# Two transformer layers, mixed attention, and a product-key expert feed-forward

A Trainium2 kernel in Tile, and a series of changes to it. Each change is traced through the code, then its result is given.

The kernel runs two mixer-and-MLP layers, then memory cross attention and sparse attention, then a product-key feed-forward with 128 expert blocks. `Stream` keeps a ring of weight tiles split into high and low parts, and `unit` issues three matmuls per chunk into PSUM banks of the tags `mm` and `acc`. Large activations share eleven slots of tag `act`. Short closures wait in `pending` and `later` and are called by `flush` and `run_later`, for example inside a following `unit`, while generators in `bgq` and `fillq` put side work between units. The tile framework derives semaphore waits from the tile accesses in the order in which the code issues them.

## The inputs

The reference program's inputs, by name, type and shape:

~~~text
x: float32 [1, 256, 1024]
c: float32 [1, 1024]
w_ada: float32 [2, 1024, 6144]
b_ada: float32 [2, 6144]
g_pre_mix: float32 [2, 1024]
g_post_mix: float32 [2, 1024]
g_pre_mlp: float32 [2, 1024]
g_post_mlp: float32 [2, 1024]
w_in: float32 [2, 1024, 4096]
w_conv_m: float32 [2, 4, 1024]
b_conv_m: float32 [2, 1024]
w_q: float32 [2, 4, 256, 256]
w_k: float32 [2, 4, 256, 256]
w_v: float32 [2, 4, 256, 256]
w_gates: float32 [2, 3072, 8]
b_gates: float32 [2, 8]
g_mh: float32 [2, 1024]
w_dw: float32 [2, 31, 1024]
b_dw: float32 [2, 1024]
g_cn: float32 [2, 1024]
b_cn: float32 [2, 1024]
w_out: float32 [2, 2048, 1024]
w_ff1: float32 [2, 1024, 4096]
w_ff2: float32 [2, 4096, 1024]
mem_2: float32 [1, 256, 1024]
rel_bias_2: float32 [32, 16]
g_mix_2: float32 [1, 1024]
w_in_2: float32 [1, 1024, 6704]
w_pool_grp_2: float32 [1, 4, 128, 128]
pool_scale_2: float32 [1, 512]
w_pool_out_2: float32 [1, 512, 1024]
w_cmp_k_2: float32 [1, 2048, 64]
w_cmp_v_2: float32 [1, 2048, 64]
pe_k_2: float32 [1, 32, 64]
pe_v_2: float32 [1, 32, 64]
w_nsa_out_2: float32 [1, 1024, 1024]
g_mem_2: float32 [1, 1024]
w_mem_kv_2: float32 [1, 1024, 1024]
w_x_out_2: float32 [1, 512, 1024]
w_o_2: float32 [1, 1024, 1024]
g_ffn_2: float32 [1, 1024]
w_peer_q_2: float32 [1, 1024, 2048]
peer_sub_keys_2: float32 [1, 8, 2, 128, 128]
peer_u_2: float32 [1, 16384, 1024]
peer_v_2: float32 [1, 16384, 1024]
g_final_2: float32 [1024]
~~~

## The kernel

This version passes the check below. Parts that the changes do not touch are left out, as marked.

~~~python
import math
from contextlib import ExitStack
import concourse.bass as bass
import concourse.tile as tile
from concourse import mybir
from concourse._compat import with_exitstack
F32 = mybir.dt.float32
F32R = mybir.dt.float32r
U32 = mybir.dt.uint32
AF = mybir.ActivationFunctionType
OP = mybir.AluOpType
PSUM = bass.MemoryType.PSUM
P = 128
T = 256
D = 1024
KC = 8
L1 = 2
N_B = 101
STORE = 72
EPS = 1e-6
COLS = {}
NCOL = 0
# ... lines 23 to 31 left out
CONST = {}
NCONST = 0
# ... lines 34 to 36 left out
class Stream:
    RAW, HI, LO = 4, 4, 3
    def __init__(self, nc, pool):
        self.nc, self.pool = nc, pool
        self.units = []
        self.n_dma = self.n_hi = self.n_lo = self.n_use = 0
        self.raw, self.hi, self.lo = {}, {}, {}
        self.sub = nc.vector
    def add(self, ap):
        self.units.append(ap)
    def pump(self):
        nc, n = self.nc, len(self.units)
        while True:
            moved = False
            while self.n_dma < n and self.n_dma < self.n_lo + self.RAW:
                t = self.pool.tile([P, KC, P], F32, name="wraw", tag="wraw", bufs=self.RAW)
# ... lines 53 to 57 left out
            if i < self.n_dma and i < self.n_use + self.HI:
                self.hi[i] = self.pool.tile([P, KC, P], F32R, name="whi", tag="whi", bufs=self.HI)
# ... lines 60 to 63 left out
            if i < self.n_hi and i < self.n_use + self.LO:
                self.lo[i] = self.pool.tile([P, KC, P], F32R, name="wlo", tag="wlo", bufs=self.LO)
# ... lines 66 to 69 left out
            if not moved:
                break
    def next(self):
        self.pump()
        i = self.n_use
        assert i < self.n_lo
        self.n_use += 1
        return self.hi.pop(i), self.lo.pop(i)
@with_exitstack
def build(ctx: ExitStack, tc: tile.TileContext, A, out, stop=None):
    nc = tc.nc
    ctx.enter_context(tc.manual_schedule())
    const = ctx.enter_context(tc.tile_pool(name="const", bufs=1))
    wp = ctx.enter_context(tc.tile_pool(name="wp", bufs=1))
    act = ctx.enter_context(tc.tile_pool(name="act", bufs=11))
    sm = ctx.enter_context(tc.tile_pool(name="sm", bufs=2))
    ps = ctx.enter_context(tc.tile_pool(name="ps", bufs=1, space=PSUM))
    dram = ctx.enter_context(tc.tile_pool(name="dram", bufs=1, space=bass.MemoryType.DRAM))
    b1_stack = ExitStack()
    b1 = b1_stack.enter_context(tc.tile_pool(name="b1", bufs=1))
    def big(name, shape=(P, KC, T), dt=F32):
        return act.tile(list(shape), dt, name=name, tag="act")
    def small(name, n=T, bufs=2):
        return sm.tile([P, n], F32, name=name, tag=name, bufs=bufs)
    def mm_bank():
        return ps.tile([P, 512], F32, name="mm", tag="mm", bufs=2)
    def aux_bank():
        return ps.tile([P, 512], F32, name="aux", tag="aux", bufs=2)
    def acc_bank():
        return ps.tile([P, 512], F32, name="acc", tag="acc", bufs=4)
    mm = nc.tensor.matmul
    sc = nc.scalar
    ve = nc.vector
    cols = const.tile([P, NCOL], F32, name="cols")
    nc.sync.dma_start(cols, A["cols"])
    def col(name, l=None, i=0, n=1):
        o, w = COLS[(name, l)] if l is not None else COLS[name]
        return cols[:, o + i:o + i + n]
    x = const.tile([P, KC, T], F32, name="x")
    nc.sync.dma_start(x, A["xT"])
    cst = const.tile([P, NCONST], F32, name="cst")
    nc.sync.dma_start(cst, A["cst"])
    def cc(name, i=0, n=None):
        o, w = CONST[name]
        return cst[:, o + i:o + i + (n or w)]
    ident = cc("ident")
    eps = const.tile([P, 1], F32, name="eps")
    nc.gpsimd.memset(eps, EPS)
    ones = {}
    for d in (1, 128, 256):
        ones[d] = const.tile([P, P], F32, name=f"ones{d}")
        nc.gpsimd.memset(ones[d], 1.0 / d)
    table = [None]
    def tab(name):
        if table[0] != name:
            sc.preload_act_table_set(name)
            table[0] = name
    LNEXP, SILU, EXP = "natural_log_exp_and_others", "silu_and_others", "exp_and_others"
    pending = []
    def flush():
        while pending:
            pending.pop(0)()
    def split_chunk(src, hi, lo):
        sc.copy(hi, src)
        pending.append(lambda: ve.tensor_tensor(out=lo, in0=src, in1=hi.bitcast(F32), op=OP.subtract))
    later = []
    def run_later():
        while later:
            later.pop(0)()
    bgq, fillq = [], []
    def step(q, n):
        while n > 0 and q:
            try:
                next(q[0])
                n -= 1
            except StopIteration:
                q.pop(0)
    def bg(n):
        step(bgq, n)
    credit = [0.0]
    def pace(budget):
        credit[0] += budget
        while bgq and credit[0] > 0:
            try:
                credit[0] -= next(bgq[0]) or 1.0
            except StopIteration:
                bgq.pop(0)
        if not bgq:
            credit[0] = 0.0
    def fill(n):
        step(fillq, n)
    def finish(g):
        for _ in g:
            pass
    ws = Stream(nc, wp)
    def three(o, hi, lo, rhs, start, stop):
        xh, xl = rhs
        mm(o, hi, xh, start=start, stop=False)
        mm(o, hi, xl, start=False, stop=False)
        mm(o, lo, xh, start=False, stop=stop)
    def unit(rhs, o, start, stop):
        flush()
        hi, lo = ws.next()
        for k in range(KC):
            three(o, hi[:, k, :], lo[:, k, :], rhs[k], start and k == 0, stop and k == KC - 1)
            if k == 3:
                run_later()
    def unit_pair(rhs, outs):
        flush()
        w = [ws.next() for _ in outs]
        for k in range(KC):
            for o, (hi, lo) in zip(outs, w):
                three(o, hi[:, k, :], lo[:, k, :], rhs[k], k == 0, k == KC - 1)
            if k == 3:
                run_later()
    def pairs(hi, lo):
        return [(hi[:, k, :], lo[:, k, :]) for k in range(KC)]
    def sum_acc(o, sq, k):
        mm(o[:, :T], ones[1], sq, start=k == 0, stop=k == KC - 1)
    def rstd_of(o):
        r = small("rs_r")
        tab(LNEXP)
        sc.activation(r, o[:, :T], AF.Ln, bias=eps, scale=1.0 / D)
        sc.activation(r, r, AF.Exp, scale=-0.5)
        return r
    def sumsq(src):
        o = aux_bank()
        for k in range(KC):
            q = small("sq", bufs=2)
            sc.activation(q, src[:, k, :], AF.Square)
            sum_acc(o, q, k)
        return o
    def modulated(src, o, scale, shift):
        r = rstd_of(o)
        hi, lo = big("h_h", dt=F32R), big("h_l", dt=F32R)
        for k in range(KC):
            t = small("ta", bufs=3)
            ve.tensor_tensor(out=t, in0=src[:, k, :], in1=r, op=OP.mult)
            h = small("tb", bufs=3)
            sc.activation(h, t, AF.Identity, bias=0.0 if shift is None else shift[:, k:k + 1],
                          scale=scale[:, k:k + 1])
            flush()
            split_chunk(h, hi[:, k, :], lo[:, k, :])
        fill(2)
        return pairs(hi, lo)
    def premod(l, g, isc):
        s = b1.tile([P, KC], F32, name="premod", tag="premod", bufs=2)
        ve.scalar_tensor_tensor(out=s, in0=mods[l][:, isc * 8:isc * 8 + 8], scalar=1.0, in1=col(g, l, n=8),
                                op0=OP.add, op1=OP.mult)
        return s
    def gated(l, g, igt):
        s = b1.tile([P, KC], F32, name="gated", tag="gated", bufs=2)
        ve.tensor_tensor(out=s, in0=mods[l][:, igt * 8:igt * 8 + 8], in1=col(g, l, n=8), op=OP.mult)
        return s
    def evict_y(o, y, k, gcol, so):
        q = small("sq", bufs=2)
        sc.activation(q, o, AF.Square)
        sc.activation(y[:, k, :], o, AF.Identity, scale=gcol[:, k:k + 1])
        later.append(lambda: sum_acc(so, q, k))
    def residual(y, so):
        run_later()
        r = rstd_of(so)
        fill(2)
        o = aux_bank()
        for k in range(KC):
            t = small("ta", bufs=3)
            ve.tensor_tensor(out=t, in0=y[:, k, :], in1=r, op=OP.mult)
            ve.tensor_tensor(out=x[:, k, :], in0=x[:, k, :], in1=t, op=OP.add)
            q = small("sq", bufs=2)
            sc.activation(q, x[:, k, :], AF.Square)
            sum_acc(o, q, k)
            if k % 2:
                fill(1)
        return o
    tab(SILU)
    csil = const.tile([P, KC], F32, name="csil")
    sc.activation(csil, col("c", n=8), AF.Silu)
    crep = const.tile([P, KC, 32], F32, name="crep")
    ve.tensor_copy(crep, csil[:, :, None].to_broadcast([P, KC, 32]))
    mods = [const.tile([P, 48], F32, name=f"mod{l}") for l in range(L1)]
    def ada(l, third, bank, ahead, eng):
        wt = {}
        def load(kc):
            if kc < KC:
                wt[kc] = big("wada", (P, 4, 512))
                eng.dma_start(wt[kc], A["w_ada"][l, kc * P:(kc + 1) * P, third * 2048:(third + 1) * 2048])
        for kc in range(ahead):
            load(kc)
        yield
        o = bank()
        for kc in range(KC):
            w = wt.pop(kc)
            for g in range(4):
                mm(o[32 * g:32 * g + 32, :], crep[:, kc, :], w[:, g, :], start=kc == 0, stop=kc == KC - 1,
                   tile_position=(0, 32 * g))
            load(kc + ahead)
            yield
        row = b1.tile([P, 512], F32, name="wide", tag="wide", bufs=3)
        sc.copy(row, o)
        yield
        tr = bank()
        for b in range(4):
            nc.tensor.transpose(tr[:, b * P:(b + 1) * P], row[:, b * P:(b + 1) * P], ident)
        m = mods[l][:, third * 16:(third + 1) * 16]
        src = tr.rearrange("p (b g r) -> p g b r", b=4, g=4)[:, :, :, 0]
        ve.tensor_tensor(out=m.rearrange("p (g b) -> p g b", b=4), in0=src,
                         in1=col("b_ada", l, third * 16, 16).rearrange("p (g b) -> p g b", b=4), op=OP.add)
        yield
    rvd = dram.tile([16, 384], F32, name="rvd")
    def bias_rows():
        relx = b1.tile([33, 16], F32, name="relx")
        nc.gpsimd.memset(relx[32:33, :], -1e30)
        nc.sync.dma_start(relx[0:32, :], A["rel"])
        oh = b1.tile([P, 512], F32, name="wide", tag="wide", bufs=3)[0:33, 0:384]
        nc.sync.dma_start(oh, A["buckets"])
        o = aux_bank()
        mm(o[0:16, 0:384], relx, oh, start=True, stop=True)
        rv = b1.tile([P, 512], F32, name="wide", tag="wide", bufs=3)[0:16, 0:384]
        ve.tensor_copy(rv, o[0:16, 0:384])
        nc.gpsimd.dma_start(rvd, rv)
    memo = {}
    def memory_prep():
        mt = big("mem")
        nc.gpsimd.dma_start(mt, A["memT"])
        yield
        o = aux_bank()
        for k in range(KC):
            q = small("sq", bufs=2)
            sc.activation(q, mt[:, k, :], AF.Square)
            later.append(lambda q=q, k=k: sum_acc(o, q, k))
            if k % 2:
                yield
        run_later()
        r = rstd_of(o)
        hi, lo = big("mem_h", dt=F32R), big("mem_l", dt=F32R)
        yield
        for k in range(KC):
            t = small("tb", bufs=3)
            ve.scalar_tensor_tensor(out=t, in0=mt[:, k, :], scalar=col("g_mem_2", i=k), in1=r, op0=OP.mult, op1=OP.mult)
            flush()
            split_chunk(t, hi[:, k, :], lo[:, k, :])
            if k % 2:
                yield
        memo["h"] = pairs(hi, lo)
        memo["kv"] = big("mkv", (P, 2, 4, T))
        yield
    def memory_keys():
        for c in range(4):
            o = mm_bank()
            hi, lo = ws.next()
            for k in range(KC):
                three(o[:, :T], hi[:, k, :], lo[:, k, :], memo["h"][k], k == 0, k == KC - 1)
                if k % 2:
                    yield
            sc.copy(memo["kv"][:, 0, c, :], o[:, :T])
    def memory_values():
        outs = [mm_bank(), mm_bank()]
        for _ in token_major(memo["h"], outs, 4, 512):
            yield
        for s in range(2):
            sc.copy(memo["kv"][:, 1, 2 * s:2 * s + 2, :].rearrange("p a b -> p (a b)"), outs[s])
    def token_major(rhs, outs, n_units, n):
        per = 1024 // n
        for u in range(n_units):
            hi, lo = ws.next()
            h2 = hi.rearrange("p a b -> p (a b)")
            l2 = lo.rearrange("p a b -> p (a b)")
# ... lines 337 to 365 left out
    cvd = [dram.tile([D, 288], F32, name=f"cvd{l}") for l in range(L1)]
    def layer(l, xo):
        h = modulated(x, xo, premod(l, "g_pre_mix", 1), mods[l][:, 0:8])
        tab(SILU)
        wg = b1.tile([P, 24, 32], F32, name="wg", tag="wg", bufs=1)
# ... lines 371 to 377 left out
        def conv_load(c):
            if c >= KC:
                return
            r = b1.tile([P, 4, 284], F32, name="cwin", tag="cwin", bufs=2)
# ... lines 382 to 386 left out
            t = b1.tile([P, 32, 32], F32, name="ctap", tag="ctap", bufs=2)
# ... lines 388 to 401 left out
        def conv_norm(c2):
# ... lines 403 to 406 left out
            sq = b1.tile([P, 512], F32, name="wide", tag="wide", bufs=3)
# ... lines 408 to 410 left out
            s2 = b1.tile([P, 512], F32, name="wide", tag="wide", bufs=3)
# ... lines 412 to 416 left out
        for c in range(KC):
# ... lines 418 to 427 left out
            ap = b1.tile([P, 288], F32, name="apad", tag="apad", bufs=2)
# ... lines 429 to 449 left out
        for c in range(KC):
            o = mm_bank()
            unit(h, o[:, :T], True, True)
            xm = xms[c] = b1.tile([P, 3 + T], F32, name="xm", tag="xm", bufs=3)
# ... lines 454 to 460 left out
        hg = b1.tile([P, KC], F32, name="hg", tag="hg", bufs=2)
# ... lines 462 to 478 left out
        vsum = b1.tile([P, 2, 4], F32, name="vsum", tag="vsum", bufs=1)
# ... lines 480 to 563 left out
        negm = b1.tile([P, 512], F32, name="wide", tag="wide", bufs=3)[:, 0:384]
        ve.tensor_scalar(negm[:, 0:T], mx, -1.0, None, op0=OP.mult)
        ve.tensor_scalar(negm[:, T:], mx[:, P:], -1.0, None, op0=OP.mult)
        rc = b1.tile([P, 2, 4], F32, name="rc", tag="rc", bufs=1)
        ve.tensor_copy(rc, rT[:, 0:T].rearrange("p (s h r) -> p s h r", s=2, h=4)[:, :, :, 0])
        ve.tensor_tensor(out=emt, in0=bcum, in1=mx, op=OP.add)
        nv = b1.tile([P, 2, 4], F32, name="nv", tag="nv", bufs=1)
# ... lines 571 to 573 left out
        def weights(hd):
            wb = mm_bank()
            mm(wb[:, 0:384], cc("sel_b", hd * P, P), negm, start=True, stop=True)
            w = b1.tile([P, 384], F32, name="mw", tag="mw", bufs=2)
            tab(LNEXP)
            sc.activation(w[:, 0:T], wb[:, 0:T], AF.Exp, bias=rc[:, 0, hd:hd + 1])
            sc.activation(w[:, T:], wb[:, T:384], AF.Exp, bias=rc[:, 1, hd:hd + 1])
            for o in (0, T):
                nc.gpsimd.affine_select(w[:, o:o + P], w[:, o:o + P], pattern=[[1, P]], compare_op=OP.is_ge,
                                        fill=0.0, base=0, channel_multiplier=-1)
            wts.append(w)
# ... lines 585 to 588 left out
        for hd in range(4):
            for s in range(2):
                ve.tensor_scalar(v[:, s, hd, :], v[:, s, hd, :], nv[:, s, hd:hd + 1], None, op0=OP.add)
            sw = b1.tile([P, 384], F32, name="msw", tag="msw", bufs=2)
# ... lines 593 to 605 left out
            sq = b1.tile([P, 512], F32, name="wide", tag="wide", bufs=3)
# ... lines 607 to 620 left out
        sc.activation(vv, vv, AF.Exp, scale=-0.5)
        bg(4)
        hmh, hml = big("hm_h", dt=F32R), big("hm_l", dt=F32R)
        for hd in range(4):
            o = acc_bank()
            mm(o[:, 0:T], cc("sel_b", hd * P, P), vv, start=True, stop=True)
            for e in range(2):
                c = hd * 2 + e
                ve.tensor_tensor(out=nsb[:, c, :], in0=nsb[:, c, :], in1=o[:, 0:T], op=OP.mult)
                flush()
                split_chunk(nsb[:, c, :], hmh[:, c, :], hml[:, c, :])
            bg(1)
        bg(10000)
        ah, al = big("a_h", dt=F32R), big("a_l", dt=F32R)
        hm = pairs(hmh, hml)
        accs = [acc_bank() for _ in range(4)]
        yo = [accs[m // 2][:, (m % 2) * T:(m % 2 + 1) * T] for m in range(KC)]
        tab(SILU)
        if l == 1 and stop is None:
            bgq.append(memory_prep())
        for m in range(KC):
            unit(hm, yo[m], m % 2 == 0, False)
            sc.activation(cv[:, m, :], cv[:, m, :], AF.Silu, bias=col("b_cn", l, m), scale=col("g_cn", l, m))
            split_chunk(cv[:, m, :], ah[:, m, :], al[:, m, :])
            bg(1)
        if l == 0:
            fillq.append(ada(1, 0, mm_bank, 4, nc.gpsimd))
            fill(1)
        elif stop is None:
            fillq.append(memory_keys())
        gc = gated(l, "g_post_mix", 2)
        y = big("y")
        so = aux_bank()
        for m in range(KC):
            unit(pairs(ah, al), yo[m], False, m % 2 == 1)
            bg(1)
            if m % 2:
                evict_y(yo[m - 1], y, m - 1, gc, so)
                evict_y(yo[m], y, m, gc, so)
        bg(1000)
        xo = residual(y, so)
        h = modulated(x, xo, premod(l, "g_pre_mlp", 4), mods[l][:, 24:32])
        fill(1000)
        accs = [acc_bank() for _ in range(4)]
        yo = [accs[m // 2][:, (m % 2) * T:(m % 2 + 1) * T] for m in range(KC)]
        gc = gated(l, "g_post_mlp", 5)
        so = None
        fs = []
        def square(c, o, fh, fl):
            r = small("ta", bufs=3)
            sc.activation(r, o, AF.Relu)
            f = small("tb", bufs=3)
            sc.activation(f, r, AF.Square)
            split_chunk(f, fh[:, c, :], fl[:, c, :])
        for kg in range(4):
            fh, fl = big("f_h", dt=F32R), big("f_l", dt=F32R)
            for c in range(KC):
                if kg == 0 and c < 2:
                    if c == 0:
                        o2 = [mm_bank()[:, :T] for _ in range(2)]
# ... lines 681 to 694 left out
            for m in range(KC):
                unit(pairs(fh, fl), yo[m], kg == 0 and m % 2 == 0, kg == 3 and m % 2 == 1)
                if kg == 3 and m % 2:
                    evict_y(yo[m - 1], y, m - 1, gc, so)
                    evict_y(yo[m], y, m, gc, so)
        return residual(y, so)
    bias_rows()
    if stop is None or stop < 2:
        finish(ada(0, 0, mm_bank, 8, nc.sync))
        xo = sumsq(x)
        for l in range(L1):
            xo = layer(l, xo)
# ... lines 707 to 709 left out
    else:
        xo = sumsq(x)
    b1_stack.close()
    if stop is not None and stop < 2:
        nc.sync.dma_start(out, x)
        return
    if stop is not None:
        finish(memory_prep())
        flush()
        finish(memory_keys())
        finish(memory_values())
    wk_stack = ctx.enter_context(ExitStack())
    wk = wk_stack.enter_context(tc.tile_pool(name="wk", bufs=1))
    wcmp = big("wcmp", (P, 2, 16, 64))
    nc.sync.dma_start(wcmp, A["wcmp"])
    pe = wk.tile([P, 2, 16], F32, name="pe")
    nc.sync.dma_start(pe, A["pe"])
    wgrp = wk.tile([P, 4, P], F32, name="wgrp")
    nc.sync.dma_start(wgrp, A["wgrp"])
    src = rvd[:, :]
    tzs = []
    for g2 in range(2):
        tz = big("tz", (P, KC, T))
        nc.sync.dma_start(tz, bass.AP(tensor=src.tensor, offset=src.offset + g2 * 8 * 384,
                                      ap=[[1, P], [384, 8], [1, T]]))
        tzs.append(tz)
    kcz = wk.tile([P, 4, 32], F32, name="kcz")
    nc.gpsimd.memset(kcz, 0.0)
    vcx = wk.tile([P, 2, 4, 32], F32, name="vcx")
    nc.gpsimd.memset(vcx, 0.0)
    vcr = wk.tile([P, 4, 4, 64], F32, name="vcr")
    nc.gpsimd.memset(vcr, 0.0)
    tcm = wk.tile([P, 2, 16, 32], F32, name="tcm")
    nc.gpsimd.memset(tcm, -1e30)
    up = wk.tile([P, 16 + T], F32, name="up")
    nc.gpsimd.memset(up[:, 0:16], 0.0)
# ... lines 746 to 750 left out
    def tokens(i, outs):
        tok = wk.tile([P, 4, T], F32, name="tok", tag="st", bufs=2)
# ... lines 753 to 757 left out
        blk = wk.tile([P, 16, 4, 15], F32, name="blk", tag="pt", bufs=2)
# ... lines 759 to 776 left out
    def spread_vc():
        tr = aux_bank()
        for gp in range(2):
            nc.tensor.transpose(tr[:, gp * P:(gp + 1) * P], vcx[:, gp].rearrange("p a b -> p (a b)"), ident)
        for r in range(4):
            b = slice(32 * r, 32 * r + 32)
            ve.tensor_copy(vcr[b, r].rearrange("p a b -> p (a b)"), tr[b, 0:T])
# ... lines 784 to 791 left out
    bgs = wk.tile([P, 2, 3, 16], F32, name="bgs")
# ... lines 793 to 796 left out
    def spread_gates():
        tr = aux_bank()
        for t in range(2):
            nc.tensor.transpose(tr[:, t * P:(t + 1) * P], bgT[:, t * P:(t + 1) * P], ident)
        ve.tensor_scalar(bgs.rearrange("p t b h -> p t (b h)"),
                         tr[:, 0:T].rearrange("p (t n) -> p t n", t=2)[:, :, 0:48], 1.0, 0.5, op0=OP.add,
                         op1=OP.mult)
        ve.tensor_scalar(bgs[:, 0, 0, :], bgs[:, 0, 0, :], cc("has"), None, op0=OP.mult)
    later.append(spread_gates)
    later.append(lambda: compress(1, blk_v))
    q = big("q")
    for c in range(KC):
# ... lines 809 to 811 left out
        if c == 0:
            later.append(spread_vc)
        if c == 1:
            for g2 in range(2):
                ve.tensor_copy(tcm[:, 1, g2 * 8:g2 * 8 + 8, 0:15], tzs[g2][:, :, 224::-16])
                ve.tensor_copy(tcm[:, 0, g2 * 8:g2 * 8 + 8, 0:7], tzs[g2][:, :, 96::-16])
    qx = big("qx", (P, 4, T))
    pct = wk.tile([P, 4, T], F32, name="pct")
    def cmp_steps(g):
        gp = g // 2
        o = aux_bank()
        for r in range(4):
            mm(o[32 * r:32 * r + 32, 0:T], kcz[:, g, :], q[:, gp * 4 + r, :], start=True, stop=True,
               tile_position=(0, 32 * r))
        s = small("tb", bufs=3)
        sc.copy(s, o[:, 0:T])
        yield
        tr = aux_bank()
        for t in range(2):
            nc.tensor.transpose(tr[:, t * P:(t + 1) * P], s[:, t * P:(t + 1) * P], ident)
        p = wk.tile([P, 2, 4, 32], F32, name="pc", tag="pc", bufs=2)
        p3 = p.rearrange("p t r c -> p (t r) c")
        ve.tensor_tensor(out=p.rearrange("p t r c -> p t (r c)"), in0=tr[:, 0:T].rearrange("p (t n) -> p t n", t=2),
                         in1=tcm[:, :, 4 * g:4 * g + 4, :].rearrange("p t r c -> p t (r c)"), op=OP.add)
        m = wk.tile([P, 2, 4], F32, name="cm", tag="cm", bufs=2)
        m2 = m.rearrange("p t r -> p (t r)")
        ve.tensor_reduce(m2, p3, axis=mybir.AxisListType.X, op=OP.max)
        ve.tensor_tensor(out=p3, in0=p3, in1=m2[:, :, None].to_broadcast([P, 8, 32]), op=OP.subtract)
        sc.activation(p3, p3, AF.Exp)
        yield
        ve.tensor_reduce(m2, p3[:, :, 0:15], axis=mybir.AxisListType.X, op=OP.add)
        ve.reciprocal(m2, m2)
        ve.tensor_tensor(out=m, in0=m, in1=bgs[:, :, 0, 4 * g:4 * g + 4], op=OP.mult)
        ve.tensor_tensor(out=p3, in0=p3, in1=m2[:, :, None].to_broadcast([P, 8, 32]), op=OP.mult)
        yield
        tr = aux_bank()
        for t in range(2):
            nc.tensor.transpose(tr[:, t * P:(t + 1) * P], p[:, t].rearrange("p r c -> p (r c)"), ident)
        sc.copy(pct[:, g, :], tr[:, 0:T])
        yield
    def cmp_all():
        gens = [cmp_steps(g) for g in range(4)]
        for n in range(7):
            for g in range(3, -1, -1):
                if 0 <= n - g < 4:
                    next(gens[g])
            yield
    bgq.append(cmp_all())
    for c in range(4):
        o = mm_bank()
        unit(h, o[:, :T], True, True)
        sc.copy(qx[:, c, :], o[:, :T])
        bg(1)
    for br in range(2):
        for gp in range(2):
            o = mm_bank()
            unit(h, o[:, :T], True, True)
            for hf in range(2):
                r = slice(64 * hf, 64 * hf + 64)
                sc.copy(kz[r, 2 * gp + hf, br * T:(br + 1) * T], o[r, :T])
            bg(1)
    bg(100)
    xo2 = []
    def cross():
        xs = 128 ** -0.5
        pt = big("xpt", (P, 4, 2, T))
        xo2.append(big("xo_hl", (P, 2, 4, T), F32R))
        ps_ = {}
        def c1(t, h2):
            if h2 == 0:
                ps_[t] = (wk.tile([P, 4, T], F32, name="xp", tag="st", bufs=2),
                          wk.tile([P, 4], F32, name="xm4", tag="xm4", bufs=2),
                          wk.tile([P, 4], F32, name="xf4", tag="xf4", bufs=2))
            p, m, f = ps_[t]
            o = acc_bank()
            for j in range(2):
                hd = 2 * h2 + j
                mm(o[:, j * T:(j + 1) * T], qx[:, hd, t * P:(t + 1) * P], mkv[:, 0, hd, :], start=True, stop=True)
            ve.tensor_reduce(m[:, 2 * h2:2 * h2 + 2], o.rearrange("p (a b) -> p a b", a=2),
                             axis=mybir.AxisListType.X, op=OP.max)
            ve.tensor_scalar(m[:, 2 * h2:2 * h2 + 2], m[:, 2 * h2:2 * h2 + 2], -xs, None, op0=OP.mult)
            for j in range(2):
                hd = 2 * h2 + j
                sc.activation(p[:, hd, :], o[:, j * T:(j + 1) * T], AF.Exp, bias=m[:, hd:hd + 1], scale=xs,
                              accum_out=f[:, hd:hd + 1])
        def c2(t):
            p, m, f = ps_[t]
            ve.reciprocal(f, f)
            for hd in range(4):
                ve.tensor_scalar(p[:, hd, :], p[:, hd, :], f[:, hd:hd + 1], None, op0=OP.mult)
# ... lines 902 to 910 left out
        def c4(hd):
            o = aux_bank()
            for mb in range(2):
                vv = mkv[:, 1].rearrange("p a b -> p (a b)")[:, mb * 512 + hd * P:mb * 512 + (hd + 1) * P]
                mm(o[:, 0:T], vv, pt[:, hd, mb, :], start=mb == 0, stop=mb == 1)
            split_chunk(o[:, 0:T], xo2[0][:, 0, hd, :], xo2[0][:, 1, hd, :])
# ... lines 917 to 937 left out
    vt = wk.tile([P, 2, 2, T], F32, name="vt")
# ... lines 939 to 946 left out
    def att_scores(u):
        g, tch, rp = u
        gp = g // 2
        ns = T if tch else P
        st = wk.tile([P, 2, 2, ns], F32, name="st", tag="st", bufs=2)
        for i in range(2):
            hd = g * 4 + rp * 2 + i
            o = acc_bank()
            rhs = kz[:, g, :].rearrange("p (b s) -> p b s", b=2)[:, :, 0:ns]
            mm(o[:, 0:2 * ns], q[:, gp * 4 + rp * 2 + i, tch * P:(tch + 1) * P], rhs, start=True, stop=True)
            tz = tzs[hd // 8][:, hd % 8, ns - 1::-1]
            ve.tensor_tensor(out=st[:, i], in0=o[:, 0:2 * ns].rearrange("p (b s) -> p b s", b=2),
                             in1=tz[:, None, :].to_broadcast([P, 2, ns]), op=OP.add)
        s4 = st.rearrange("p i b s -> p (i b) s")
        m = wk.tile([P, 2, 2], F32, name="sm4", tag="sm4", bufs=3)
        m4 = m.rearrange("p i b -> p (i b)")
        ve.tensor_reduce(m4, s4, axis=mybir.AxisListType.X, op=OP.max, negate=True)
        f = wk.tile([P, 2, 2], F32, name="sf4", tag="sf4", bufs=3)
        f4 = f.rearrange("p i b -> p (i b)")
        for n in range(4):
            sc.activation(s4[:, n, :], s4[:, n, :], AF.Exp, bias=m4[:, n:n + 1], accum_out=f4[:, n:n + 1])
        return st, f
    def att_scale(u, st, f):
        g, tch, rp = u
        s4 = st.rearrange("p i b s -> p (i b) s")
# ... lines 972 to 977 left out
    def att_transpose(u, st):
        g, tch, rp = u
        nb = 2 if tch else 1
        pt = wk.tile([P, 2 * nb, 2, P], F32, name="pt", tag="pt", bufs=2)
        for b2 in range(nb):
            tr = aux_bank()
            for j in range(2):
                br, sb = (b2, j) if nb == 2 else (j, 0)
                for i in range(2):
                    nc.tensor.transpose(tr[:, (j * 2 + i) * P:(j * 2 + i + 1) * P], st[:, i, br, sb * P:(sb + 1) * P],
                                        ident)
            sc.copy(pt[:, 2 * b2:2 * b2 + 2].rearrange("p a i t -> p (a i t)"), tr)
        return pt
    onhl = []
    def att_values(u, pt):
        g, tch, rp = u
        nb = 2 if tch else 1
        gp, hf = g // 2, g % 2
        r = slice(64 * hf, 64 * hf + 64)
        o = acc_bank()
        for n in range(2 * nb):
            br, sb = (n // 2, n % 2) if nb == 2 else (n, 0)
            mm(o[r, 0:T], vt[:, br, sb, g * 64:(g + 1) * 64], pt[:, n].rearrange("p i t -> p (i t)"), start=n == 0,
               stop=False, tile_position=(0, 64 * hf))
        for i in range(2):
            mm(o[r, i * P:(i + 1) * P], vcr[:, rp * 2 + i, g, :], pct[:, g, tch * P:(tch + 1) * P], start=False,
               stop=i == 1, tile_position=(0, 64 * hf))
        c = gp * 4 + rp * 2
        o2 = o[r, 0:T].rearrange("p (i t) -> p i t", i=2)
        split_chunk(o2, onhl[0][r, c:c + 2, tch * P:(tch + 1) * P], onhl[1][r, c:c + 2, tch * P:(tch + 1) * P])
    def attention():
        onhl.extend((big("on_h", dt=F32R), big("on_l", dt=F32R)))
        us = [(g, tch, rp) for g in range(4) for rp in range(2) for tch in (1, 0)]
        n = len(us)
        sts, pts = {}, {}
        for i in range(n + 2):
            if 0 <= i - 1 < n:
                att_scale(us[i - 1], *sts[i - 1])
            if i < n:
                sts[i] = att_scores(us[i])
            yield
            if 0 <= i - 2 < n:
                att_values(us[i - 2], pts.pop(i - 2))
            if 0 <= i - 1 < n:
                pts[i - 1] = att_transpose(us[i - 1], sts.pop(i - 1)[0])
            yield
    pl2 = big("pl_hl", (P, 2, 4, T), F32R)
    plh, pll = pl2[:, 0], pl2[:, 1]
    def pool_mix(g, pl):
        o = mm_bank()
        mm(o[:, :T], wgrp[:, g, :], pl, start=True, stop=True)
        t = small("tb", bufs=3)
        sc.activation(t, o[:, :T], AF.Copy, scale=col("pool_scale_2", i=g))
        split_chunk(t, plh[:, g, :], pll[:, g, :])
    for g in range(4):
        o = mm_bank()
# ... lines 1034 to 1037 left out
        d = 1
        while d < w:
            b = small("pa", 16 + T, bufs=2)
            ve.tensor_tensor(out=b[:, d:], in0=a[:, d:], in1=a[:, 0:16 + T - d], op=OP.add)
            nc.gpsimd.memset(b[:, 0:d], 0.0)
# ... lines 1043 to 1070 left out
    def y_half(rh, rl, key):
        def f(o, c):
            if c % 2 == 0:
                half[key] = ws.next()
            hi, lo = half[key]
            for k in range(4):
                n = (c % 2) * 4 + k
                three(o, hi[:, n, :], lo[:, n, :], (rh[:, k, :], rl[:, k, :]), k == 0, k == 3)
        return f
# ... lines 1080 to 1092 left out
    def project(c, o):
        ve.scalar_tensor_tensor(out=x[:, c, :], in0=o[:, :T], scalar=0.5, in1=x[:, c, :], op0=OP.mult, op1=OP.add)
        sq = small("sq", bufs=2)
        sc.activation(sq, x[:, c, :], AF.Square)
        later.append(lambda: sum_acc(xo, sq, c))
# ... lines 1098 to 1112 left out
    pp = ctx.enter_context(tc.tile_pool(name="pp", bufs=1))
    h = modulated(x, xo, col("g_ffn_2", n=8), None)
    sk = big("sk", (P, 16, P))
    nc.sync.dma_start(sk, A["sk"])
    iota = pp.tile([P, P], F32, name="iota")
    nc.gpsimd.iota(iota, pattern=[[1, P]], base=0, channel_multiplier=0, allow_small_or_imprecise_dtypes=True)
    sv = pp.tile([P, 2, 16, 16], F32, name="sv")
    iu = pp.tile([P, 2, 16, 16], U32, name="iu")
    icol, jcol, gcol = [pp.tile([P, T], F32, name=n) for n in ("icol", "jcol", "gcol")]
    def top16(src, val, idx):
        w = pp.tile([P, T], F32, name="tk", tag="tk", bufs=2)[:, 0:src.shape[-1]]
        ve.max(val[:, 0:8], src)
        ve.max_index(idx[:, 0:8], val[:, 0:8], src)
        ve.match_replace(w, val[:, 0:8], src, -3e38)
        ve.max(val[:, 8:16], w)
        ve.max_index(idx[:, 8:16], val[:, 8:16], w)
    def keys(grp, t, bank):
        for i in range(4):
            hp = grp * 4 + i
            top16(bank[:, i * P:(i + 1) * P], sv[:, t, hp, :], iu[:, t, hp, :])
            yield 1.7
    def route(t):
        X = mybir.AxisListType.X
        fi = pp.tile([P, 16, 16], F32, name="fi", tag="fi", bufs=1)
        ve.tensor_copy(fi, iu[:, t])
        cand = pp.tile([P, 8, 16, 16], F32, name="cand", tag="st8", bufs=2)
        s2 = sv[:, t].rearrange("p (h s) k -> p h s k", s=2)
        f2 = fi.rearrange("p (h s) k -> p h s k", s=2)
        ve.tensor_tensor(out=cand, in0=s2[:, :, 0, :, None].to_broadcast([P, 8, 16, 16]),
                         in1=s2[:, :, 1, None, :].to_broadcast([P, 8, 16, 16]), op=OP.add)
        best = pp.tile([P, 8, 16], F32, name="best", tag="best", bufs=1)
        pos = pp.tile([P, 2, 8, 16], U32, name="pos", tag="pos", bufs=1)
        yield 2.7
        for hd in range(8):
            top16(cand[:, hd].rearrange("p a b -> p (a b)"), best[:, hd, :], pos[:, 0, hd, :])
            yield 2.4
        ve.tensor_scalar(pos[:, 1], pos[:, 0], 15, None, op0=OP.bitwise_and)
        ve.tensor_scalar(pos[:, 0], pos[:, 0], 4, None, op0=OP.logical_shift_right)
        pf = pp.tile([P, 2, 8, 16], F32, name="pf", tag="pf", bufs=1)
        ve.tensor_copy(pf, pos)
        top = pp.tile([P, 8], F32, name="top", tag="top", bufs=1)
        ve.tensor_copy(top, best[:, :, 0])
        ve.tensor_tensor(out=best, in0=best, in1=top[:, :, None].to_broadcast([P, 8, 16]), op=OP.subtract)
        sc.activation(best, best, AF.Exp)
        sm8 = pp.tile([P, 8], F32, name="sm8", tag="sm8", bufs=1)
        ve.tensor_reduce(sm8, best, axis=X, op=OP.add)
        ve.reciprocal(sm8, sm8)
        ve.tensor_tensor(out=best, in0=best, in1=sm8[:, :, None].to_broadcast([P, 8, 16]), op=OP.mult)
        yield 2.0
        dst = [best.rearrange("p h k -> p (h k)")]
        for s in range(2):
            eq = pp.tile([P, 8, 16, 16], F32, name="eq", tag="st8", bufs=2)
            ve.tensor_tensor(out=eq.rearrange("p h k a -> p (h k) a"),
                             in0=pf[:, s].rearrange("p h k -> p (h k)")[:, :, None].to_broadcast([P, P, 16]),
                             in1=iota[:, None, 0:16].to_broadcast([P, P, 16]), op=OP.is_equal)
            yield 2.4
            ve.tensor_tensor(out=eq, in0=eq, in1=f2[:, :, s, None, :].to_broadcast([P, 8, 16, 16]), op=OP.mult)
            yield 2.4
            ids = pf[:, s].rearrange("p h k -> p (h k)")
            ve.tensor_reduce(ids, eq.rearrange("p h k a -> p (h k) a"), axis=X, op=OP.add)
            dst.append(ids)
            yield 2.4
        tr = aux_bank()
        for n, d in enumerate(dst):
            nc.tensor.transpose(tr[:, n * P:(n + 1) * P], d, ident)
        for n, d in enumerate((gcol, icol, jcol)):
            ve.tensor_copy(d[:, t * P:(t + 1) * P], tr[:, n * P:(n + 1) * P])
        yield
    NB = 4
    KBUD, UBUD, WCOST = 2.6, 2.6, 1.2
    wd = dram.tile([16, P, P * 16], F32, name="wd")
    def onehots(b):
        oa = pp.tile([P, NB, P], F32, name="oa", tag="oa", bufs=2)
        ob = pp.tile([P, NB, P], F32, name="ob", tag="ob", bufs=2)
        for i in range(NB):
            t = b * NB + i
            ve.tensor_scalar(oa[:, i, :], iota, icol[:, t:t + 1], None, op0=OP.is_equal)
            ve.tensor_scalar(ob[:, i, :], iota, jcol[:, t:t + 1], gcol[:, t:t + 1], op0=OP.is_equal, op1=OP.mult)
        return oa, ob
    wts = {}
    def load_w(jb):
        w = pp.tile([P, 16, 8, 16], F32, name="wt", tag="st8", bufs=2)
        nc.sync.dma_start(w.rearrange("p g j t -> p g (j t)"),
                          wd[:, :, jb * 128:(jb + 1) * 128].rearrange("g p n -> p g n"))
        wts[jb] = w
    def weights():
        nxt = onehots(0)
        stg = None
        for b in range(T // NB):
            oa, ob = nxt
            if b + 1 < T // NB:
                nxt = onehots(b + 1)
            o = aux_bank()
            for i in range(NB):
                mm(o[:, i * P:(i + 1) * P], oa[:, i, :], ob[:, i, :], start=True, stop=True)
            if b % 4 == 0:
                stg = pp.tile([P, P, 16], F32, name="stg", tag="st8", bufs=2)
            sc.copy(stg[:, :, (b % 4) * NB:(b % 4 + 1) * NB], o.rearrange("p (t j) -> p j t", t=NB))
            if b % 4 == 3:
                sc.dma_start(wd[b // 4, :, :], stg.rearrange("p j t -> p (j t)"))
            yield WCOST
        load_w(0)
    ws.sub = nc.gpsimd
    gens = []
    for grp in range(4):
        while any(g.gi_frame is not None for g in gens[:max(0, 2 * grp - 2)]):
            bg(1)
        banks = [acc_bank(), acc_bank()]
        for i in range(4):
            hp = grp * 4 + i
            o = mm_bank()
            unit(h, o[:, :T], True, True)
            qc = small("ta", bufs=3)
            sc.copy(qc, o[:, :T])
            def score(i=i, hp=hp, qc=qc, banks=banks):
                for t in range(2):
                    mm(banks[t][:, i * P:(i + 1) * P], qc[:, t * P:(t + 1) * P], sk[:, hp, :], start=True, stop=True)
            later.append(score)
            pace(KBUD)
        def select(grp=grp, banks=banks):
            for t in range(2):
                g = keys(grp, t, banks[t])
                gens.append(g)
                bgq.append(g)
        later.append(select)
    later.append(lambda: bgq.extend([route(0), route(1), weights()]))
    store = [big(f"store{i}") for i in range(STORE // 8)]
    def slot(j):
        j %= STORE
        return store[j // 8][:, j % 8, :]
    def u_unit(j):
        o = mm_bank()
        unit(h, o[:, :T], True, True)
        return o
    for j in range(STORE):
        o = u_unit(j)
        sc.activation(slot(j), o[:, :T], AF.Gelu)
        pace(UBUD)
    bg(10000)
    ws.sub = nc.vector
    def weighted(j):
        if j % 8 == 0 and j // 8 + 1 < 16:
            load_w(j // 8 + 1)
        w = wts[j // 8][:, :, j % 8, :]
        g = small("ta", bufs=3)
        ve.tensor_tensor(out=g.rearrange("p (a b) -> p a b", a=16), in0=slot(j).rearrange("p (a b) -> p a b", a=16),
                         in1=w, op=OP.mult)
        return g
    def split(g):
        gh = pp.tile([P, T], F32R, name="gh", tag="gh", bufs=2)
        gl = pp.tile([P, T], F32R, name="gl", tag="gl", bufs=2)
        split_chunk(g, gh, gl)
        flush()
        return gh, gl
    accs = [acc_bank() for _ in range(4)]
    yo = [accs[m // 2][:, (m % 2) * T:(m % 2 + 1) * T] for m in range(KC)]
    nxt = split(weighted(0))
    for j in range(P):
        gh, gl = nxt
        if j + STORE < P:
            o = u_unit(j + STORE)
            sc.activation(slot(j), o[:, :T], AF.Gelu)
        g = weighted(j + 1) if j + 1 < P else None
# ... lines 1276 to 1294 left out
def layout(inp):
    import numpy as np
    f = {k: np.asarray(v) for k, v in inp.items()}
    def colmat(v, w):
        return v.reshape(w, P).T
    def actT(v):
        return v.reshape(T, KC, P).transpose(2, 1, 0)
    cols = np.zeros((P, NCOL), np.float32)
    def put(name, l, a):
        o, w = COLS[(name, l)] if l is not None else COLS[name]
        cols[:, o:o + w] = a
# ... lines 1306 to 1321 left out
    def putc(name, a):
        o, w = CONST[name]
        cst[:, o:o + w] = a
# ... lines 1325 to 1331 left out
    def tiles(w):
        K, M = w.shape
        return w.reshape(K // P, P, M // P, P).transpose(2, 1, 0, 3)
# ... lines 1335 to 1359 left out
    def kvc(i):
        return w2[:, o_kv + 256 * i:o_kv + 256 * (i + 1)]
    def rows(w, n):
        return w.reshape(w.shape[0] * n // 1024 // P, 1024 // n, P, n).transpose(0, 2, 1, 3).reshape(-1, P, KC, P)
    def halves(w):
        t = tiles(w)
        return t.reshape(4, 2, P, 4, P).transpose(0, 2, 1, 3, 4).reshape(4, P, KC, P)
# ... lines 1367 to 1402 left out
def kernel(**inputs):
# ... lines 1404 to 1408 left out
    aps = {n: nc.dram_tensor(n, a.shape, mybir.dt.from_np(a.dtype), kind="ExternalInput").ap()
           for n, a in arrays.items()}
    out = nc.dram_tensor("out", (P, KC, T), F32, kind="ExternalOutput").ap()
# ... lines 1412 to 1416 left out
~~~

## The check

Each version is built for the chip and then run in the instruction-level simulator with its race detector on. The run must end, and the outputs must be finite and agree with the reference within bounds. A version can fail by a data race (a PSUM bank conflict among them), a semaphore race, a deadlock, NaN or inf, wrong values, a read of memory that it has not written, or a refusal by the build. The simulator fills memory that was never written with NaN and refuses most reads of bytes that still belong to an earlier tile. Tile gives a tile its slot at its first write; tiles of one tag take their slots in the order in which the code first writes them, while other ready work may be reordered; a deadlock over slots is found when the kernel is built.

## Change 1, to the kernel above

~~~diff
--- before.py
+++ after.py
@@ -16,7 +16,7 @@
 KC = 8
 L1 = 2
 N_B = 101
-STORE = 72
+STORE = 56
 EPS = 1e-6
 COLS = {}
 NCOL = 0
@@ -96,7 +96,8 @@
     def aux_bank():
         return ps.tile([P, 512], F32, name="aux", tag="aux", bufs=2)
     def acc_bank():
-        return ps.tile([P, 512], F32, name="acc", tag="acc", bufs=4)
+        import sys
+        return ps.tile([P, 512], F32, name=f"acc{sys._getframe(1).f_lineno}", tag="acc", bufs=4)
     mm = nc.tensor.matmul
     sc = nc.scalar
     ve = nc.vector
@@ -146,16 +147,6 @@
                 q.pop(0)
     def bg(n):
         step(bgq, n)
-    credit = [0.0]
-    def pace(budget):
-        credit[0] += budget
-        while bgq and credit[0] > 0:
-            try:
-                credit[0] -= next(bgq[0]) or 1.0
-            except StopIteration:
-                bgq.pop(0)
-        if not bgq:
-            credit[0] = 0.0
     def fill(n):
         step(fillq, n)
     def finish(g):
@@ -1130,7 +1121,7 @@
         for i in range(4):
             hp = grp * 4 + i
             top16(bank[:, i * P:(i + 1) * P], sv[:, t, hp, :], iu[:, t, hp, :])
-            yield 1.7
+            yield
     def route(t):
         X = mybir.AxisListType.X
         fi = pp.tile([P, 16, 16], F32, name="fi", tag="fi", bufs=1)
@@ -1142,10 +1133,10 @@
                          in1=s2[:, :, 1, None, :].to_broadcast([P, 8, 16, 16]), op=OP.add)
         best = pp.tile([P, 8, 16], F32, name="best", tag="best", bufs=1)
         pos = pp.tile([P, 2, 8, 16], U32, name="pos", tag="pos", bufs=1)
-        yield 2.7
+        yield
         for hd in range(8):
             top16(cand[:, hd].rearrange("p a b -> p (a b)"), best[:, hd, :], pos[:, 0, hd, :])
-            yield 2.4
+            yield
         ve.tensor_scalar(pos[:, 1], pos[:, 0], 15, None, op0=OP.bitwise_and)
         ve.tensor_scalar(pos[:, 0], pos[:, 0], 4, None, op0=OP.logical_shift_right)
         pf = pp.tile([P, 2, 8, 16], F32, name="pf", tag="pf", bufs=1)
@@ -1158,20 +1149,20 @@
         ve.tensor_reduce(sm8, best, axis=X, op=OP.add)
         ve.reciprocal(sm8, sm8)
         ve.tensor_tensor(out=best, in0=best, in1=sm8[:, :, None].to_broadcast([P, 8, 16]), op=OP.mult)
-        yield 2.0
+        yield
         dst = [best.rearrange("p h k -> p (h k)")]
         for s in range(2):
             eq = pp.tile([P, 8, 16, 16], F32, name="eq", tag="st8", bufs=2)
             ve.tensor_tensor(out=eq.rearrange("p h k a -> p (h k) a"),
                              in0=pf[:, s].rearrange("p h k -> p (h k)")[:, :, None].to_broadcast([P, P, 16]),
                              in1=iota[:, None, 0:16].to_broadcast([P, P, 16]), op=OP.is_equal)
-            yield 2.4
+            yield
             ve.tensor_tensor(out=eq, in0=eq, in1=f2[:, :, s, None, :].to_broadcast([P, 8, 16, 16]), op=OP.mult)
-            yield 2.4
+            yield
             ids = pf[:, s].rearrange("p h k -> p (h k)")
             ve.tensor_reduce(ids, eq.rearrange("p h k a -> p (h k) a"), axis=X, op=OP.add)
             dst.append(ids)
-            yield 2.4
+            yield
         tr = aux_bank()
         for n, d in enumerate(dst):
             nc.tensor.transpose(tr[:, n * P:(n + 1) * P], d, ident)
@@ -1179,7 +1170,7 @@
             ve.tensor_copy(d[:, t * P:(t + 1) * P], tr[:, n * P:(n + 1) * P])
         yield
     NB = 4
-    KBUD, UBUD, WCOST = 2.6, 2.6, 1.2
+    NBG = 2
     wd = dram.tile([16, P, P * 16], F32, name="wd")
     def onehots(b):
         oa = pp.tile([P, NB, P], F32, name="oa", tag="oa", bufs=2)
@@ -1189,12 +1180,6 @@
             ve.tensor_scalar(oa[:, i, :], iota, icol[:, t:t + 1], None, op0=OP.is_equal)
             ve.tensor_scalar(ob[:, i, :], iota, jcol[:, t:t + 1], gcol[:, t:t + 1], op0=OP.is_equal, op1=OP.mult)
         return oa, ob
-    wts = {}
-    def load_w(jb):
-        w = pp.tile([P, 16, 8, 16], F32, name="wt", tag="st8", bufs=2)
-        nc.sync.dma_start(w.rearrange("p g j t -> p g (j t)"),
-                          wd[:, :, jb * 128:(jb + 1) * 128].rearrange("g p n -> p g n"))
-        wts[jb] = w
     def weights():
         nxt = onehots(0)
         stg = None
@@ -1210,8 +1195,7 @@
             sc.copy(stg[:, :, (b % 4) * NB:(b % 4 + 1) * NB], o.rearrange("p (t j) -> p j t", t=NB))
             if b % 4 == 3:
                 sc.dma_start(wd[b // 4, :, :], stg.rearrange("p j t -> p (j t)"))
-            yield WCOST
-        load_w(0)
+            yield
     ws.sub = nc.gpsimd
     gens = []
     for grp in range(4):
@@ -1224,11 +1208,11 @@
             unit(h, o[:, :T], True, True)
             qc = small("ta", bufs=3)
             sc.copy(qc, o[:, :T])
-            def score(i=i, hp=hp, qc=qc, banks=banks):
+            def score(i=i, hp=hp, qc=qc):
                 for t in range(2):
                     mm(banks[t][:, i * P:(i + 1) * P], qc[:, t * P:(t + 1) * P], sk[:, hp, :], start=True, stop=True)
             later.append(score)
-            pace(KBUD)
+            bg(2)
         def select(grp=grp, banks=banks):
             for t in range(2):
                 g = keys(grp, t, banks[t])
@@ -1247,12 +1231,21 @@
     for j in range(STORE):
         o = u_unit(j)
         sc.activation(slot(j), o[:, :T], AF.Gelu)
-        pace(UBUD)
+        bg(NBG)
     bg(10000)
     ws.sub = nc.vector
+    wts = {}
+    def load_w(jb):
+        w = big("wt", (P, 16, 8, 16))
+        nc.sync.dma_start(w.rearrange("p g j t -> p g (j t)"),
+                          wd[:, :, jb * 128:(jb + 1) * 128].rearrange("g p n -> p g n"))
+        wts[jb] = w
     def weighted(j):
-        if j % 8 == 0 and j // 8 + 1 < 16:
-            load_w(j // 8 + 1)
+        if j % 8 == 0:
+            if j == 0:
+                load_w(0)
+            if j // 8 + 1 < 16:
+                load_w(j // 8 + 1)
         w = wts[j // 8][:, :, j % 8, :]
         g = small("ta", bufs=3)
         ve.tensor_tensor(out=g.rearrange("p (a b) -> p a b", a=16), in0=slot(j).rearrange("p (a b) -> p a b", a=16),
~~~

The change lowers `STORE` to 56, replaces `pace` with fixed `bg` counts, moves the `wt` tiles to tag `act`, names acc tiles by line, and drops `banks=banks` from `score`. Two things are to be checked: whether each deferred `score` writes the `banks` of its own `grp`, and whether the eleven `act` slots hold `h`, the `store` tiles and two `wt` tiles.

`score` is put into `later` and called by `run_later()` at `k == 3` of the next `unit`. Its defaults are now `i=i, hp=hp, qc=qc`, so `banks` is looked up in `build` when the call happens. For `i` 0 to 2 the next `unit` belongs to the same `grp`. For `i` = 3 of `grp` 0 the next `unit` follows `banks = [acc_bank(), acc_bank()]` of `grp` 1, so columns 384:512 go into the banks of `grp` 1.

`select` still binds `banks=banks`, so `keys(0, t, banks[t])` holds the old pair. Its fourth `top16` reads `bank[:, 384:512]`, which no matmul of this tile wrote. Tag `acc` has four slots that earlier phases filled; `att_scores` writes all 512 columns when `ns` is `T`. Those bytes still belong to an earlier tile, and on a chip the top 16 would come from stale values.

In `act`, two tiles of `h`, 56 / 8 = 7 `store` tiles and two `wt` tiles make eleven, which fits. The read in `keys` is refused.

Verdict: it reads memory that it has not written, or goes out of bounds.

Result: the version read memory that it had not written, or went out of bounds.

~~~text
RuntimeError: Attempt to read data for psum tensor acc1204_14428 (id: 484) accessed memory that's potentially conflicting with
  - acc945_13357 (line 100, id: 444)
~~~

## Change 2, to the kernel above

~~~diff
--- before.py
+++ after.py
@@ -16,7 +16,7 @@
 KC = 8
 L1 = 2
 N_B = 101
-STORE = 72
+STORE = 56
 EPS = 1e-6
 COLS = {}
 NCOL = 0
@@ -146,16 +146,6 @@
                 q.pop(0)
     def bg(n):
         step(bgq, n)
-    credit = [0.0]
-    def pace(budget):
-        credit[0] += budget
-        while bgq and credit[0] > 0:
-            try:
-                credit[0] -= next(bgq[0]) or 1.0
-            except StopIteration:
-                bgq.pop(0)
-        if not bgq:
-            credit[0] = 0.0
     def fill(n):
         step(fillq, n)
     def finish(g):
@@ -1130,7 +1120,7 @@
         for i in range(4):
             hp = grp * 4 + i
             top16(bank[:, i * P:(i + 1) * P], sv[:, t, hp, :], iu[:, t, hp, :])
-            yield 1.7
+            yield
     def route(t):
         X = mybir.AxisListType.X
         fi = pp.tile([P, 16, 16], F32, name="fi", tag="fi", bufs=1)
@@ -1142,10 +1132,10 @@
                          in1=s2[:, :, 1, None, :].to_broadcast([P, 8, 16, 16]), op=OP.add)
         best = pp.tile([P, 8, 16], F32, name="best", tag="best", bufs=1)
         pos = pp.tile([P, 2, 8, 16], U32, name="pos", tag="pos", bufs=1)
-        yield 2.7
+        yield
         for hd in range(8):
             top16(cand[:, hd].rearrange("p a b -> p (a b)"), best[:, hd, :], pos[:, 0, hd, :])
-            yield 2.4
+            yield
         ve.tensor_scalar(pos[:, 1], pos[:, 0], 15, None, op0=OP.bitwise_and)
         ve.tensor_scalar(pos[:, 0], pos[:, 0], 4, None, op0=OP.logical_shift_right)
         pf = pp.tile([P, 2, 8, 16], F32, name="pf", tag="pf", bufs=1)
@@ -1158,20 +1148,20 @@
         ve.tensor_reduce(sm8, best, axis=X, op=OP.add)
         ve.reciprocal(sm8, sm8)
         ve.tensor_tensor(out=best, in0=best, in1=sm8[:, :, None].to_broadcast([P, 8, 16]), op=OP.mult)
-        yield 2.0
+        yield
         dst = [best.rearrange("p h k -> p (h k)")]
         for s in range(2):
             eq = pp.tile([P, 8, 16, 16], F32, name="eq", tag="st8", bufs=2)
             ve.tensor_tensor(out=eq.rearrange("p h k a -> p (h k) a"),
                              in0=pf[:, s].rearrange("p h k -> p (h k)")[:, :, None].to_broadcast([P, P, 16]),
                              in1=iota[:, None, 0:16].to_broadcast([P, P, 16]), op=OP.is_equal)
-            yield 2.4
+            yield
             ve.tensor_tensor(out=eq, in0=eq, in1=f2[:, :, s, None, :].to_broadcast([P, 8, 16, 16]), op=OP.mult)
-            yield 2.4
+            yield
             ids = pf[:, s].rearrange("p h k -> p (h k)")
             ve.tensor_reduce(ids, eq.rearrange("p h k a -> p (h k) a"), axis=X, op=OP.add)
             dst.append(ids)
-            yield 2.4
+            yield
         tr = aux_bank()
         for n, d in enumerate(dst):
             nc.tensor.transpose(tr[:, n * P:(n + 1) * P], d, ident)
@@ -1179,7 +1169,7 @@
             ve.tensor_copy(d[:, t * P:(t + 1) * P], tr[:, n * P:(n + 1) * P])
         yield
     NB = 4
-    KBUD, UBUD, WCOST = 2.6, 2.6, 1.2
+    NBG = 2
     wd = dram.tile([16, P, P * 16], F32, name="wd")
     def onehots(b):
         oa = pp.tile([P, NB, P], F32, name="oa", tag="oa", bufs=2)
@@ -1189,12 +1179,6 @@
             ve.tensor_scalar(oa[:, i, :], iota, icol[:, t:t + 1], None, op0=OP.is_equal)
             ve.tensor_scalar(ob[:, i, :], iota, jcol[:, t:t + 1], gcol[:, t:t + 1], op0=OP.is_equal, op1=OP.mult)
         return oa, ob
-    wts = {}
-    def load_w(jb):
-        w = pp.tile([P, 16, 8, 16], F32, name="wt", tag="st8", bufs=2)
-        nc.sync.dma_start(w.rearrange("p g j t -> p g (j t)"),
-                          wd[:, :, jb * 128:(jb + 1) * 128].rearrange("g p n -> p g n"))
-        wts[jb] = w
     def weights():
         nxt = onehots(0)
         stg = None
@@ -1210,8 +1194,7 @@
             sc.copy(stg[:, :, (b % 4) * NB:(b % 4 + 1) * NB], o.rearrange("p (t j) -> p j t", t=NB))
             if b % 4 == 3:
                 sc.dma_start(wd[b // 4, :, :], stg.rearrange("p j t -> p (j t)"))
-            yield WCOST
-        load_w(0)
+            yield
     ws.sub = nc.gpsimd
     gens = []
     for grp in range(4):
@@ -1228,7 +1211,7 @@
                 for t in range(2):
                     mm(banks[t][:, i * P:(i + 1) * P], qc[:, t * P:(t + 1) * P], sk[:, hp, :], start=True, stop=True)
             later.append(score)
-            pace(KBUD)
+            bg(2)
         def select(grp=grp, banks=banks):
             for t in range(2):
                 g = keys(grp, t, banks[t])
@@ -1247,12 +1230,21 @@
     for j in range(STORE):
         o = u_unit(j)
         sc.activation(slot(j), o[:, :T], AF.Gelu)
-        pace(UBUD)
+        bg(NBG)
     bg(10000)
     ws.sub = nc.vector
+    wts = {}
+    def load_w(jb):
+        w = big("wt", (P, 16, 8, 16))
+        nc.sync.dma_start(w.rearrange("p g j t -> p g (j t)"),
+                          wd[:, :, jb * 128:(jb + 1) * 128].rearrange("g p n -> p g n"))
+        wts[jb] = w
     def weighted(j):
-        if j % 8 == 0 and j // 8 + 1 < 16:
-            load_w(j // 8 + 1)
+        if j % 8 == 0:
+            if j == 0:
+                load_w(0)
+            if j // 8 + 1 < 16:
+                load_w(j // 8 + 1)
         w = wts[j // 8][:, :, j % 8, :]
         g = small("ta", bufs=3)
         ve.tensor_tensor(out=g.rearrange("p (a b) -> p a b", a=16), in0=slot(j).rearrange("p (a b) -> p a b", a=16),
~~~

The change lowers `STORE` to 56, replaces the cost-based `pace` with fixed `bg` counts, and moves `load_w` after the drain with its `wt` tiles in tag `act`. Two things are to be checked: whether the eleven `act` slots hold `h`, the `store` tiles and two `wt` tiles, and whether every write of `wd` by `weights` is ordered before `load_w` reads it.

`modulated` makes `h` of two `act` tiles, `STORE // 8` gives seven `store` tiles, and `weighted` keeps the current and the next `wt`. That is 2 + 7 + 2 = 11, the `bufs=11` of the pool. `sk` is a further `act` tile, but its last read is the `score` of `grp` 3, called in `u_unit(0)`, long before the first `wt` is written. `load_w(2)` is issued at `j` = 8, after the eight multiplies that read `wts[0]`, so it inherits a slot whose readers are all issued.

`wd` is written by 16 calls of `sc.dma_start`, one per four batches of `weights`. The generators in `bgq` hold 32 steps of `keys`, 34 of `route` and 64 of `weights`, and `bg(10000)` drains what `bg(2)` and `bg(NBG)` left. `load_w(0)` follows that line, so all 16 writes precede every read. The Trainium skill's page "DMA: Bandwidth & Descriptors" says that queues do not order such transfers. The framework tracks `wd` as a tile and waits on the completion semaphores.

Verdict: it passes the check.

Result: the version passed the check.

## Change 3, on top of change 2

~~~diff
--- before.py
+++ after.py
@@ -16,7 +16,7 @@
 KC = 8
 L1 = 2
 N_B = 101
-STORE = 56
+STORE = 72
 EPS = 1e-6
 COLS = {}
 NCOL = 0
~~~

The change raises `STORE` from 56 to 72, so nine `store` tiles are kept in tag `act` where seven were. Two things are to be checked: whether the eleven `act` slots suffice for the `store` tiles, `h` and the `wt` tiles live together, and whether `slot(j + STORE)` is overwritten only after `weighted(j)` has read it.

`h` is two `act` tiles, and `big(f"store{i}")` is now made for 72 / 8 = 9 values of `i`. The `STORE` loop writes all nine before `weighted(0)`. The slot of `sk` is free again by then, so these tiles hold 2 + 9 = 11 of `bufs=11`. `load_w(0)` then first writes a `wt` tile, the twelfth, and must wait for one of the eleven to be released.

`slot(j + STORE)` is `slot(j)`, and `weighted(j)` is issued before the Gelu of `u_unit(j + STORE)`, so that order is kept. It also closes the circle. The multiply of `weighted(0)` reads the `wt` tile that has no slot. The Gelu into `slot(72)` waits for that multiply and keeps its `mm` bank. `gh` is split from that multiply's result, and under `manual_schedule` the matmuls of `j` = 0 that read it come before `u_unit(73)`, so `u_unit(73)` cannot start. `h` is read until `u_unit(127)` at `j` = 55, and each `store` tile is still owed reads by `weighted`. No `act` slot is ever released.

Verdict: it deadlocks.

Result: the version deadlocked.

~~~text
DeadlockException: Deadlock detected!
Tile wt_18724 (needed by I-18725, InstDMACopy from kernel.py::1239) is waiting for a slot of tag 'act' of pool 'act' (bufs=11); all of that tag's slots are held by h_h_14369, h_l_14370, store0_15139, store1_15140, store2_15141, store3_15142, store4_15143, store5_15144, store6_15145, store7_15146, store8_15147.
If the tiles on a line above must be live at the same time, raise bufs= for their tag or give some of them another tag.
  line 1404, in kernel: with tile.TileContext(nc) as tc:
~~~

## Change 4, on top of change 2

~~~diff
--- before.py
+++ after.py
@@ -1198,7 +1198,7 @@
     ws.sub = nc.gpsimd
     gens = []
     for grp in range(4):
-        while any(g.gi_frame is not None for g in gens[:max(0, 2 * grp - 2)]):
+        while len(gens) > 2 and not all(g.gi_frame is None for g in gens[:-2]):
             bg(1)
         banks = [acc_bank(), acc_bank()]
         for i in range(4):
@@ -1207,18 +1207,16 @@
             unit(h, o[:, :T], True, True)
             qc = small("ta", bufs=3)
             sc.copy(qc, o[:, :T])
-            def score(i=i, hp=hp, qc=qc, banks=banks):
-                for t in range(2):
-                    mm(banks[t][:, i * P:(i + 1) * P], qc[:, t * P:(t + 1) * P], sk[:, hp, :], start=True, stop=True)
-            later.append(score)
+            for t in range(2):
+                mm(banks[t][:, i * P:(i + 1) * P], qc[:, t * P:(t + 1) * P], sk[:, hp, :], start=True, stop=True)
             bg(2)
-        def select(grp=grp, banks=banks):
-            for t in range(2):
-                g = keys(grp, t, banks[t])
-                gens.append(g)
-                bgq.append(g)
-        later.append(select)
-    later.append(lambda: bgq.extend([route(0), route(1), weights()]))
+        for t in range(2):
+            g = keys(grp, t, banks[t])
+            gens.append(g)
+            bgq.append(g)
+    for t in range(2):
+        bgq.append(route(t))
+    bgq.append(weights())
     store = [big(f"store{i}") for i in range(STORE // 8)]
     def slot(j):
         j %= STORE
~~~

The change issues the score matmuls directly after `qc` is copied and appends `keys`, `route` and `weights` to `bgq` at once instead of through `later`. Two things are to be checked: whether the wait on `gens[:-2]` has the `keys` of a bank pair issued before `acc_bank` reuses its slots, and whether all score matmuls into `banks` are issued before `keys` reads them.

`gens` grows by two at the end of each `grp`. At `grp` 0 and 1 its length is 0 and 2, the guard is false, and the two bank pairs take the four slots of tag `acc`. At `grp` 2 the length is 4 and `gens[:-2]` is the pair of `grp` 0; `bg(1)` repeats until both frames are `None`. Each finished `keys` has issued its four `top16` calls, so every read of the oldest pair precedes the score matmul that takes its slot. At `grp` 3 the slice holds four generators, those of `grp` 0 and 1.

Each `i` issues two matmuls, one per bank, into columns `i * P:(i + 1) * P`, so eight fill both banks before `keys(grp, t, banks[t])` is created. Each quarter gets a single matmul with `start=True`; the Trainium skill's page "PSUM — Partial Sum Buffer" says this clears status bits over the bank, while the data stays. The `bg(2)` inside the loop cannot reach the `keys` of its own group, which join `bgq` after the loop. `step` works on `q[0]`, so `route` and `weights` start after all eight `keys`.

Verdict: it passes the check.

Result: the version passed the check.
